# A change to a kernel

A Trainium2 kernel in Tile. Each change is traced through the code before it is run; then its result is given, and at the end why.

## The inputs

From the reference program:

~~~python
D_MODEL = 1024
BATCH = 1
SEQ = 128
DEPTH = 1
DEC_BATCH = 1
DEC_SEQ = 512
PAST_LEN = 256
GRID_W = 64
ML_HEADS = 4
ML_HEAD_DIM = D_MODEL // ML_HEADS
ML_WIDTH = ML_HEADS * ML_HEAD_DIM
DA_HEADS = 8
DA_HEAD_DIM = D_MODEL // (2 * DA_HEADS)
DA_V_DIM = 2 * DA_HEAD_DIM
DA_QK_WIDTH = 2 * DA_HEADS * DA_HEAD_DIM
DA_WIDTH = DA_HEADS * DA_V_DIM
D_FF = 2816
N_MOD = 9
N_GATE_COLS = 4 * ML_HEADS
CHUNK = 128
Q_BLOCK = 128
ROPE_BASE = 10000.0
EPS = 1e-6
IN_SIZES = (ML_WIDTH, ML_WIDTH, ML_WIDTH, ML_WIDTH, N_GATE_COLS,
            DA_QK_WIDTH, DA_QK_WIDTH, DA_WIDTH, D_MODEL, D_MODEL)
D_IN = 4 * ML_WIDTH + N_GATE_COLS + 2 * DA_QK_WIDTH + DA_WIDTH + 2 * D_MODEL
kernel_name = 'diffusion_hybrid_mlstm_diffattn_step'
~~~

The reference program's inputs, by name, type and shape:

~~~text
x_prompt: float32 [1, 128, 1024]
x_sample: float32 [1, 512, 1024]
c: float32 [1, 1024]
cache_k: float32 [1, 1, 256, 8, 2, 64]
cache_v: float32 [1, 1, 256, 8, 128]
state_C: float32 [1, 1, 2, 4, 256, 256]
state_n: float32 [1, 1, 2, 4, 256]
state_m: float32 [1, 1, 2, 4]
c_ctx: float32 [1024]
w_ada: float32 [1, 1024, 9216]
b_ada: float32 [1, 9216]
g_norm: float32 [1, 3, 1024]
ffn1_w1: float32 [1, 1024, 2816]
ffn1_w3: float32 [1, 1024, 2816]
ffn1_w2: float32 [1, 2816, 1024]
ffn2_w1: float32 [1, 1024, 2816]
ffn2_w3: float32 [1, 1024, 2816]
ffn2_w2: float32 [1, 2816, 1024]
w_in: float32 [1, 1024, 9232]
b_gate: float32 [1, 16]
g_qn: float32 [1, 64]
g_kn: float32 [1, 64]
lam_q1: float32 [1, 64]
lam_k1: float32 [1, 64]
lam_q2: float32 [1, 64]
lam_k2: float32 [1, 64]
g_sub: float32 [1, 128]
g_mh: float32 [1, 4, 256]
w_br_m: float32 [1, 1024, 1024]
w_br_d: float32 [1, 1024, 1024]
w_out: float32 [1, 1024, 1024]
~~~

## The kernel

This version passes the check below. Parts that the changes do not touch are left out, as marked.

~~~python
from contextlib import ExitStack, contextmanager
import concourse.bass as bass
import concourse.tile as tile
from concourse import mybir
from concourse._compat import with_exitstack
F32 = mybir.dt.float32
F32R = mybir.dt.float32r
BF16 = mybir.dt.bfloat16
AF = mybir.ActivationFunctionType
ALU = mybir.AluOpType
AX = mybir.AxisListType
PSUM = bass.MemoryType.PSUM
# ... lines 13 to 18 left out
HALF = T // 2
KT = D // 128
FB = F // 256
EPS = 1e-6
# ... lines 23 to 26 left out
def tile_trunk(ctx: ExitStack, tc: tile.TileContext, a: dict):
    nc = tc.nc
    vec = nc.vector
    as_written = [False]
    def placed(ins):
        if as_written[0] is in_row:
            i = ins.ins
            if i.engine in in_row:
                tc.add_manual_dep(
                    i, in_row[i.engine].name, mybir.DependencyInfo(mybir.DependencyClass.NoSync, mybir.DependencyReason.DATA),
                    reason="written",
                )
            in_row[i.engine] = i
        elif as_written[0]:
            tc.keep_in_program_order(ins)
        return ins
    def act(*args, **kw):
        return placed(nc.scalar.activation(*args, **kw))
    def tt(eng, out, in0, in1, op):
        return placed(eng.tensor_tensor(out=out, in0=in0, in1=in1, op=op))
    def stt(out, in0, scalar, in1, op0, op1):
        return placed(vec.scalar_tensor_tensor(out=out, in0=in0, scalar=scalar, in1=in1, op0=op0, op1=op1))
    def ts(out, in0, s1, op0, s2=None, op1=None):
        if s2 is None:
            placed(vec.tensor_scalar(out=out, in0=in0, scalar1=s1, scalar2=None, op0=op0))
        else:
            placed(vec.tensor_scalar(out=out, in0=in0, scalar1=s1, scalar2=s2, op0=op0, op1=op1))
    in_row = {}
    @contextmanager
    def written():
        was, as_written[0] = as_written[0], in_row
        yield
        as_written[0] = was
# ... lines 60 to 67 left out
    cp = ctx.enter_context(tc.tile_pool(name="const", bufs=1))
    rawp = ctx.enter_context(tc.tile_pool(name="raw", bufs=2))
# ... lines 70 to 101 left out
    scale = cp.tile([128, 3, KT, 2], F32, name="scale")
# ... lines 103 to 112 left out
    def split_into(h, lo, src, raw=None):
        raw = load_raw(src) if raw is None else raw
# ... lines 115 to 123 left out
        mm(ps, lh, rh, start=first, stop=False)
        mm(ps, lh, rl, start=False, stop=False)
        mm(ps, ll, rh, start=False, stop=last)
# ... lines 127 to 129 left out
        def tile(self, shape, dtype, tag, name):
            i = self.order.pop(0)
            self.order.append(i)
            return self.pool.tile(shape, dtype, tag=f"b{i}", name=name)
    def newton_rsqrt(y, v, tmp):
        stt(tmp, y, -0.5, y, ALU.mult, ALU.mult)
        tt(vec, tmp, tmp, v, ALU.mult)
        stt(y, tmp, 1.5, y, ALU.add, ALU.mult)
    def rstd_of(pool, ss, inv_n, shape, tag, bufs=1, ytag=None, ybufs=1):
        v = pool.tile(shape, F32, tag=tag + "v", name="rv", bufs=bufs)
        y = pool.tile(shape, F32, tag=ytag or tag + "y", name="ry", bufs=max(bufs, ybufs))
        t = pool.tile(shape, F32, tag=tag + "t", name="rt", bufs=bufs)
        ts(v, ss, inv_n, ALU.mult, EPS, ALU.add)
        act(t, v, AF.Ln)
        act(y, t, AF.Exp, scale=-0.5)
        newton_rsqrt(y, v, t)
        return y
    class Stats:
# ... lines 148 to 151 left out
        def add(self, d):
            xs = self.x[d][:, half(self.hf)]
            self.n += 1
            if self.n == 1:
                act(self.acc, xs, AF.Square)
                return
            tag, bufs = ("nsq", 2) if self.hf else ("nt", 2) if self.n < KT else ("nrv", 1)
            sq = self.tmp.tile([128, HALF], F32, tag=tag, name="nsq", bufs=bufs)
            self.at_act = act(sq, xs, AF.Square)
            if self.n < KT:
                self.at_vec = tt(vec, self.acc, self.acc, sq, ALU.add)
            else:
                self.end = sq
        def rstd(self, psum):
            ps = psum.tile([128, 512], F32, tag="mm", name="ps_ss")
# ... lines 167 to 190 left out
        return psum.tile([128, 512], F32, tag="mm", name="ps_f")[:, :HALF]
    class Granule:
# ... lines 193 to 195 left out
            self.raw = rawp.tile([128, 2048], F32, tag="raw", name="raw")[:, : 512 * self.nk].rearrange("p (k n) -> p k n", n=256)
# ... lines 197 to 200 left out
        def parts(self, fp):
            nk, raw = self.nk, self.raw
            lo, hi = raw[:, :, 0:128], raw[:, :, 128:256]
            B, C = self.two(fp, "B", 1024, 2), self.two(fp, "C", 512, 3)
# ... lines 205 to 215 left out
        def sums(self):
            nk = self.nk
            t = self.two(wp, "w", 2048, None)
            flat = self.raw.rearrange("p k n -> p (k n)")
            act(t[0], flat, AF.Copy)
            self.split_at = tt(vec, t[1], flat, t[0].bitcast(F32), ALU.subtract).ins
            for i, o in ((S1, 0), (S3, 128), (A22, 256 * nk), (S2, 256 * nk + 128)):
                self.w[i] = [[w[:, o + 256 * k : o + 256 * k + 128] for k in range(nk)] for w in t]
    class Whole(Granule):
        def split(self, fp=None, t=None):
# ... lines 226 to 231 left out
            else:
                B, C = ([fp.tile([128, m], F32R, tag=tag + c, name="w" + tag, bufs=b) for c in "HL"] for tag, m, b in (("B", 1024, 2), ("C", 512, 3)))
# ... lines 234 to 245 left out
    class Winograd:
        begun = None
        def operand_sums(self, pair):
# ... lines 249 to 268 left out
            def low(i, r):
                kh, hf = places[i][0]
                ks = slice(2 * r, 2 * r + 2)
                next_of_vec(SS[i][:, 1, ks], a[r][kh][hf], SS[i][:, 0, ks].bitcast(F32), ALU.subtract)
# ... lines 273 to 290 left out
        def copy_of(self, p, tag, bufs=1, **kw):
# ... lines 292 to 294 left out
        def products(self, work, between, then=(), ahead=None, prepared=False, narrow=0):
# ... lines 296 to 306 left out
            for i, (gr, A, done, used) in enumerate(work):
# ... lines 308 to 322 left out
                X, Y, Z = acc_tile(psum), acc_tile(psum), acc_tile(psum)
# ... lines 324 to 361 left out
        def add(self, p, u):
            t = self.tmp.tile([128, HALF], F32, tag="nrt", name="t")
            tt(vec, t, p, u, ALU.add)
            return t
    class HalfStep(Winograd):
# ... lines 367 to 392 left out
        def store_g(self, SO, b):
# ... lines 394 to 397 left out
            for tag, c0, c1 in (("gA", 0, 4), ("gB", 4, 7)):
                if c0 < n:
# ... lines 400 to 403 left out
                    def store(g=g, c0=c0, c1=c1):
                        for i in range(2):
                            nc.sync.dma_start(out=self.g_dram[c0:c1, :, i, b, :].rearrange("s p n -> p s n"), in_=g[:, i].bitcast(F32))
# ... lines 407 to 415 left out
        def up_done(self, b):
            box = {}
# ... lines 418 to 434 left out
            def f(raw):
                n = b1 - b0
                for h in range(2):
                    ins = dma(raw[:, h * n : (h + 1) * n], self.w2[b0:b1, :, h, 256 * j : 256 * j + 256].rearrange("b p n -> p b n"))
                return ins.ins
# ... lines 440 to 445 left out
        def run_first(self, x, gate, final, between, ahead, freed):
# ... lines 447 to 458 left out
            second = down[0][1].load
# ... lines 460 to 545 left out
        def run(self, x, gate, final, ahead, aside, add_pair):
# ... lines 547 to 556 left out
            second = down[1].load
# ... lines 558 to 640 left out
        def tile(self, behind=None):
            self.n -= 1
            n, (raw, junk) = self.todo.pop(0), self.next.pop(0)
            ct = 16 + n
            with ExitStack() as st:
                if behind is not None:
                    st.enter_context(tc.issue_after(behind.ins))
                for v in range(2):
                    placed(vec.tensor_tensor_reduce(
                        out=junk, in0=raw, in1=self.csil[:, v, :], op0=ALU.mult, op1=ALU.add, scale=1.0, scalar=0.0,
                        accum_out=mod[:, ct, v : v + 1],
                    ))
            self.fetch()
            m = n // 8
            self.left[m] -= 1
            if self.left[m] == 0:
                j = slice(16 + 8 * m, 24 + 8 * m)
                tt(vec, mod[:, j, :], mod[:, j, :], b_ada[:, j, None].to_broadcast([128, 8, 2]), ALU.add)
                if m in self.then:
                    self.then[m]()
# ... lines 661 to 663 left out
    with ExitStack() as ph:
        fp = ph.enter_context(tc.tile_pool(name="ffn1", bufs=1))
        psum = Banks(ph.enter_context(tc.tile_pool(name="ps1", bufs=1, space=PSUM)))
# ... lines 667 to 674 left out
        class Opening:
# ... lines 676 to 682 left out
                t = psum.tile([128, 512], F32, tag="mm", name=name)
# ... lines 684 to 692 left out
                    fp.tile([128, 1024], F32R, tag="B" + c, name="sq", bufs=2)[:, : 2 * HALF].bitcast(F32).rearrange("p (d n) -> p d n", d=2)
# ... lines 694 to 706 left out
            def add_squares(self, hf, r):
                sq = self.sq[r]
# ... lines 709 to 721 left out
            def divide(self, hf, r, n=2, at=0):
                xs = x_all[:, 2 * r + at : 2 * r + at + n, half(hf)]
                tt(vec, xs, xs, self.rs[hf][:, None, :].to_broadcast([128, n, HALF]), ALU.mult)
            def product(self, k):
                raw = self.raw.pop(k)
                ps = psum.tile([128, 512], F32, tag="mm", name="ps_a")
# ... lines 728 to 740 left out
                ps = psum.tile([128, 512], F32, tag="mm", name="ps_at")
# ... lines 742 to 758 left out
        raws = [rawp.tile([128, 2048], F32, tag="raw", name="raw") for _ in range(2)]
# ... lines 760 to 790 left out
        psum.order = [4, 5, 6]
# ... lines 792 to 815 left out
        psum.order = [0, 1, 2, 3, 4, 5, 6, 7]
        first = acc()
        psum.order = [4, 5, 6]
        for k in range(KT):
            def ahead(k=k):
# ... lines 821 to 828 left out
                elif k % 2 == 0 and k + 2 < KT:
                    start.divide(0, (k + 2) // 2)
# ... lines 831 to 834 left out
            step(first, k, 0, ahead)
# ... lines 836 to 852 left out
        gated = [hs.work.pop(0)[2] for _ in range(2)]
        whole = [Whole(4, gr.fetch) for gr in hs.up[:2]]
        for w in whole:
            w.load()
        hs.begin_gated(0)
        psum.order = [4, 5, 6, 7, 0, 1, 2, 3]
        second = acc()
        w1 = [fp.tile([128, n], F32R, tag=tag, name="w" + tag, bufs=bufs) for tag, n, bufs in (("gA", 2048, 1), ("gB", 2048, 1))]
        for k in range(KT):
            if k + 2 < KT:
                if k in (1, 3):
                    start.divide(1, (k + 3) // 2)
                start.norm(1, k + 2)
            step(second, k, 1)
            if k == 5:
                whole[0].split(t=[((0, 2048, w1[0]),), ((0, 2048, w1[1]),)])
                hs.up[2].load()
                silu_table()
                for f in range(2):
                    hs.gate_plain(f, 0, (first[f, 0], first[f, 1]))
        end, at_act = start.at_vec, hs.at_act
        as_written[0] = False
        for f in range(2):
            hs.gate_plain(f, 1, (second[f, 0], second[f, 1]))
# ... lines 877 to 882 left out
        whole_units(whole[0], gated[0], ((0, 1), (1, 1), (0, 0), (1, 0)))
        with tc.issue_after(end.ins), tc.issue_after(at_act.ins):
            third, fourth = hs.operand_sums(lambda r: x_all[:, 2 * r : 2 * r + 2, :])
        whole[1].split()
        hs.up[3].load()
        hs.store_g(hs.SO, 0)
        whole_units(whole[1], gated[1], ((0, 0), (1, 0), (0, 1), (1, 1)))
        with tc.issue_after(end.ins), tc.issue_after(at_act.ins):
            hs.work[0][0].parts(fp)
            hs.work[0][0].sums()
        columns = Columns(56)
        columns.then = {
            0: lambda: ts(half_m[:, 0], m_of(2), 0.5, ALU.mult), 2: lambda: scale_of(1, 4), 5: lambda: scale_of(2, 7),
            6: lambda: ts(half_m[:, 1], m_of(8), 0.5, ALU.mult),
        }
        def load_columns(src):
            raw = ada_p[0].tile([128, D], F32, tag="raw", name="raw_a", bufs=2)
# ... lines 900 to 914 left out
        box = {}
        places = []
        def add_pair(g):
            ps = slice(2 * g, 2 * g + 2)
            nc.gpsimd.dma_start(out=box["x"][1][:, ps, :], in_=a["x"][:, ps, :], accum_op=ALU.add)
# ... lines 920 to 927 left out
        def modulation(i, at):
            adds(i, at)
            if i < 20:
# ... lines 931 to 934 left out
                elif at and i == 18:
                    csil = fp.tile([128, 2, D], F32, tag="gB", name="csil")
                    places.append(csil)
                    dma(csil, csil_dram.partition_broadcast(128))
                    ada.close()
                    box["x"] = residual()
            elif at or 20 < i < 24 or i >= 28:
                if (i, at) == (20, 1):
# ... lines 943 to 946 left out
                    raws.insert(0, raws.pop())
# ... lines 948 to 952 left out
        def load_columns_down(src):
            raws.append(raws.pop(0))
# ... lines 955 to 957 left out
        def resid():
            box["l"] = [box["x"][1][:, d, :] for d in range(KT)]
            return box["l"]
        def to_mixing(d, hf):
            if not stats:
                stats.extend(Stats(box["l"], h, ntmp) for h in range(2))
            stats[hf].add(d)
            if d % 2:
                dma(x_dram[:, d - 1 : d + 1, half(hf)], box["x"][1][:, d - 1 : d + 1, half(hf)])
# ... lines 967 to 969 left out
        def norm2(psum, hf):
            rs = stats[hf].rstd(psum)
            xa, (hH, hL), shift = box["x"][1], hh2, m_of(3)
            for g in range(4):
                xs = xa[:, 2 * g : 2 * g + 2, half(hf)]
                tt(vec, xs, xs, rs[:, None, :].to_broadcast([128, 2, HALF]), ALU.mult)
                for d in (2 * g, 2 * g + 1):
                    for s0, s1, j in SEGS[hf]:
                        xd, sc, sh = xa[:, d, s0:s1], scale[:, 1, d, j : j + 1], shift[:, d, j : j + 1]
                        act(hH[:, d, s0:s1], xd, AF.Identity, scale=sc, bias=sh)
                        if hf == 0:
                            act(xd, xd, AF.Identity, scale=sc, bias=sh)
                        else:
                            ts(xd, xd, sc, ALU.mult, sh, ALU.add)
                ins = tt(vec, hL[:, 2 * g : 2 * g + 2, half(hf)], xs, hH[:, 2 * g : 2 * g + 2, half(hf)].bitcast(F32), ALU.subtract)
            return ins.ins
        class Now:
            def __getitem__(self, d):
                return box["l"][d]
        x = Now()
        hs.run_first(resid, half_m[:, 0], to_mixing, lambda i, at: modulation(i + 2, at), third, freed)
    x_stack = box["x"][0]
# ... lines 992 to 994 left out
        p = psum.tile([128, 512], F32, tag="mm", name="ps_t")
# ... lines 996 to 1001 left out
        ps = [psum.tile([128, 512], F32, tag="mm", name="ps_t")[:, :256] for _ in jobs]
# ... lines 1003 to 1009 left out
    def feat_unit(psum, w, mt, hf, evac, z=None):
        cs = half(hf)
        p = psum.tile([128, 512], F32, tag="mm", name="ps_p")
# ... lines 1013 to 1021 left out
    class Fill:
# ... lines 1023 to 1028 left out
        def granule(self, src, units):
            self.q.append([src, units, None, None])
        def pair(self, srcs, units):
            for half in range(2):
                self.q.append([(srcs, half), units if half else None, None, None])
# ... lines 1034 to 1036 left out
            raw = rawp.tile([128, 2048], F32, tag="raw", name="raw")
# ... lines 1038 to 1041 left out
        def place(self, i):
# ... lines 1043 to 1048 left out
            self.live.append(key)
            return [pool.tile([128, 2048], F32R, tag=key + t, name="w" + t) for t in "HL"]
        def high(self, i):
            if i < len(self.q) and self.q[i][2] is None:
# ... lines 1053 to 1058 left out
                act(h, raw, AF.Copy)
                self.lows.append(lambda: tt(vec, lo, raw, h.bitcast(F32), ALU.subtract))
                return True
        def low(self):
            if self.lows:
                self.lows.pop(0)()
                return True
        def prefetch(self, i):
            self.high(i)
            while i == 0 and self.low():
                pass
# ... lines 1070 to 1078 left out
        def one(self):
            if not self.q:
                return
            first = self.q[0]
            wide = first[1] is None
            g = self.q[1] if wide else first
# ... lines 1085 to 1087 left out
            if wide and len(g[1]) % 2:
                self.high(1)
                while self.low():
                    pass
            if self.eager:
                self.prefetch(1)
                self.low()
            cost, f = g[1].pop(0)
            f((first[2], g[2]) if wide else g[2])
            if wide and len(g[1]) <= 1 or not g[1]:
                self.live.pop(0)
# ... lines 1099 to 1107 left out
        def slot(self, least=1, weight=1.0):
            self.due += self.rate * weight
            while self.q and (least > 0 or self.due > 1.4):
                self.one()
                least -= 1
        def drain(self, keep=0):
            while len(self.q) > keep:
# ... lines 1115 to 1118 left out
        at = [None]
# ... lines 1120 to 1132 left out
    def feat_units(psum, evac, z=None):
# ... lines 1134 to 1154 left out
    att = ExitStack()
    qk = att.enter_context(tc.tile_pool(name="qk", bufs=1))
    ps_s = att.enter_context(tc.tile_pool(name="ps2s", bufs=1, space=PSUM))
    banks, wide_ps = ExitStack(), []
    psum = banks.enter_context(tc.tile_pool(name="ps2", bufs=5, space=PSUM))
    fill = Fill()
    def gate_products():
        raw = load(rawp, [128, KT, 128], a["w_g"], tag="raw", name="wg_raw")
        wgH = wide_p.tile([128, KT, 128], F32R, tag="BH", name="wgH", bufs=2)
        wgL = wide_p.tile([128, KT, 128], F32R, tag="BL", name="wgL", bufs=2)
        act(wgH, raw, AF.Copy)
# ... lines 1166 to 1171 left out
    def gate_rows(gt, ps):
# ... lines 1173 to 1183 left out
        act(e, e, AF.Exp, scale=-1.0)
        act(e, e, AF.Ln, bias=1.0)
# ... lines 1186 to 1191 left out
        vec.tensor_tensor_scan(out=b[0:4], data0=keep[0:4], data1=lf[0:4], initial=0.0, op0=ALU.mult, op1=ALU.add)
        vec.tensor_tensor_scan(out=b[32:36, ::-1], data0=keep[32:36, ::-1], data1=lf[32:36, ::-1], initial=0.0, op0=ALU.mult, op1=ALU.add)
        yield
        tt(vec, u, ig, b, ALU.subtract)
        A, M = keep, lf
        vec.memset(A, 0.0)
        vec.tensor_copy(A[0:32, 128:512:128], b[0:32, 127:511:128])
        vec.tensor_copy(A[32:64, 127:511:128], b[32:64, 128:512:128])
        vec.memset(M, 0.0)
        yield
        for d0, fl in ((0, False), (32, True)):
            r = slice(d0, d0 + 4)
            for c0, c1, init in ((0, 512, m0[r, 0:1]), (512, 640, 0.0)):
# ... lines 1205 to 1207 left out
                vec.tensor_tensor_scan(out=v(M), data0=v(A), data1=v(u), initial=init, op0=ALU.add, op1=ALU.max)
# ... lines 1209 to 1222 left out
        act(dc, dc, AF.Exp)
# ... lines 1224 to 1226 left out
        ts(nM, M, -1.0, ALU.mult)
# ... lines 1228 to 1232 left out
        def r3(t):
            return t.rearrange("p (c t) -> p c t", c=5)
        tt(vec, r3(e), r3(u), Ml[:, :, None].to_broadcast([64, 5, 128]), ALU.subtract)
        act(QA[64:128], e, AF.Exp)
        tt(vec, r3(ig), r3(nM), MP[:, :, None].to_broadcast([64, 5, 128]), ALU.add)
        act(QB[0:64], ig, AF.Exp)
        tt(vec, b, nM, b, ALU.subtract)
        ts(b, b, 87.0, ALU.min)
        act(QB[64:128], b, AF.Exp)
# ... lines 1242 to 1245 left out
        Q_at[0] = j, load(ap, [128, T], qq_dram[:, j, :], tag="asq", name="QQ")
    def gate_cols():
        j, Q = Q_at[0]
        for i0, n in ((0, 4), (4, 1)):
            p = psum.tile([128, 4, 128], F32, tag="mm", name="ps_c")
            for i in range(n):
                tr(p[:, i, :], Q[:, (i0 + i) * 128 : (i0 + i + 1) * 128], ident)
            vec.tensor_copy(
                cols[:, i0 : i0 + n, 2 * j : 2 * j + 2, :].rearrange("p i q (d h) -> p i (q d) h", d=2),
                p[:, :n].rearrange("p i (b c) -> p i b c", c=32)[:, :, :, 0:4],
            )
    def rope_place(of):
        if not late_p:
# ... lines 1259 to 1307 stand in the diff
        def make():
            v_tok[pr] = t = ap.tile([128, 7, 256], F32, tag="vtok", name="v_tok", bufs=2)
            nc.sync.dma_start(out=t[:, 4:6, :], in_=a["cache_v"][:, :, pr * 256 : (pr + 1) * 256])
            def evac(p, i):
                act(t[:, i if i < 4 else 6, :], p, AF.Copy)
                if i == 4:
                    nc.sync.dma_start(out=a["new_v"][:, pr * 256 : (pr + 1) * 256], in_=t[:, 6, :])
            return evac
        return a["w_dv"][pr], make
    class Head:
        def __init__(self, hd):
            self.hd = hd
            self.pr, self.h = divmod(hd, 2)
# ... lines 1321 to 1324 left out
        def pack_queries(self):
            hs = slice(self.h * 128, (self.h + 1) * 128)
            qv = q_tok[self.pr][:, :, hs].rearrange("p t (c d) -> p t c d", c=2)
            self.qpk = ap.tile([128, 5, 4, 64], F32R, tag="pk", name="qpk", bufs=2)
            act(self.qpk[:, :, 0::3, :], qv, AF.Copy)
            tt(vec, self.qpk[:, :, 1:3, :], qv, self.qpk[:, :, 0::3, :].bitcast(F32), ALU.subtract)
        def pack_keys(self):
            hs = slice(self.h * 128, (self.h + 1) * 128)
            kv = self.kv = k_tok[self.pr][:, :, hs].rearrange("p t (c d) -> p t c d", c=2)
            self.kpk = ap.tile([128, 5, 4, 64], F32R, tag="pk", name="kpk", bufs=2)
            for i in range(2):
                self.at_act = act(self.kpk[:, :, i::2, :], kv, AF.Copy)
        def turn_features(self, pk, dst, key, ev):
            for i0, n in ((0, 2), (2, 2), (4, 1)):
                p = psum.tile([128, 2, 2, 128], F32R, tag="mm", name="ps_qkT")
# ... lines 1340 to 1345 left out
        def queries(self):
# ... lines 1347 to 1350 left out
            self.turn_features(self.qpk, self.qT, False, lambda o, i: act(o, i, AF.Copy))
            self.kp2 = ap.tile([128, 5, 4, 64], F32R, tag="pk", name="kp2", bufs=2)
            for i in range(2):
                self.at_vec = tt(vec, self.kp2[:, :, i::2, :], self.kv, self.kpk[:, :, i::2, :].bitcast(F32), ALU.subtract)
            ck = load(ap, [128, 2, 256], a["cache_kd"][:, self.hd], tag="asq", name="ck")
            act(self.kH[:, :, 512:768], ck, AF.Copy)
            tt(vec, self.kL[:, :, 512:768], ck, self.kH[:, :, 512:768].bitcast(F32), ALU.subtract)
        def keys(self, part):
            if part == 0:
                self.turn_features(self.kpk, self.kH, True, lambda o, i: vec.tensor_copy(o, i))
            else:
                self.turn_features(self.kp2, self.kL, True, lambda o, i: act(o, i, AF.Copy))
        def scores(self, qi):
# ... lines 1364 to 1381 left out
            placed(vec.tensor_reduce(out=mn, in_=sv, axis=AX.X, op=ALU.min))
            self.s[qi] = sv, 768 if qi < 4 else 128, mn, sm, rc
        def soft(self, qi):
# ... lines 1385 to 1387 left out
            for c, p in enumerate((p0, p1)):
                self.exp = act(p[:, :w], sv[:, c, :], AF.Exp, bias=mn[:, c : c + 1], scale=-1.0, accum_out=sm[:, c : c + 1])
            self.s[qi] = p0, p1, w, sm, rc
        def mix(self, qi):
            p0, p1, w, sm, rc = self.s[qi]
            r = ap.tile([128, 1], F32, tag="r", name="r", bufs=2)
            placed(vec.reciprocal(rc, sm))
# ... lines 1395 to 1397 left out
        def turn(self, qi):
# ... lines 1399 to 1401 left out
            for k0 in range(0, nk, 4):
                n = min(4, nk - k0)
                p = psum.tile([128, 4, 128], F32, tag="mm", name="ps_wT")
                for k in range(n):
                    tr(p[:, k, :], p0[:, (k0 + k) * 128 : (k0 + k + 1) * 128], ident)
                act(wT[:, k0 : k0 + n, :], p[:, :n, :], AF.Copy)
            self.s[qi] = (wT, rc)
        def values(self, qi):
            wT, rc = self.s.pop(qi)
            nk = 6 if qi < 4 else 1
            p = psum.tile([128, 512], F32, tag="mm", name="ps_o")
            p = p[:, :128]
            for k in range(nk):
                kk = k if qi < 4 else 6
                mm(p, wT[:, k, :], v_tok[self.pr][:, kk, self.h * 128 : (self.h + 1) * 128], start=k == 0, stop=k == nk - 1)
            ts(self.ao[:, qi, :], p, rc[:, 0:1], ALU.mult)
        def finish_norm(self):
            ao = self.ao
            sq = ap.tile([128, 5, 128], F32, tag="asq", name="asq")
            act(sq, ao, AF.Square)
            ss = ap.tile([128, 5], F32, tag="ass", name="ass")
            vec.tensor_reduce(out=ss, in_=sq, axis=AX.X, op=ALU.add)
            rs = rstd_of(ap, ss, 1.0 / 128, [128, 5], "ao")
            tt(vec, ao, ao, rs[:, :, None].to_broadcast([128, 5, 128]), ALU.mult)
        def finish(self):
            aT = ap.tile([128, T], F32, tag="asq", name="aT")
            for i0, n in ((0, 4), (4, 1)):
                p = psum.tile([128, 4, 128], F32, tag="mm", name="ps_aT")
                for i in range(n):
                    tr(p[:, i, :], self.ao[:, i0 + i, :], ident)
                act(aT[:, i0 * 128 : (i0 + n) * 128], p.rearrange("p a b -> p (a b)")[:, : n * 128], AF.Copy, scale=gs[0])
            nc.sync.dma_start(out=aT_dram[:, self.hd, :], in_=aT)
    def gate_evac(dst, g, pool):
        def f(p, mt, hf):
            t = pool().tile([128, HALF], F32, tag="stage", name="stage", bufs=2)
            act(t, p, AF.Copy)
            nc.sync.dma_start(out=dst[:, 2 * g + mt, half(hf)], in_=t)
# ... lines 1439 to 1441 left out
    def begin_pools():
        gates.close()
        late_p.append(att.enter_context(tc.tile_pool(name="late", bufs=1, reuse_waits="tile")))
        fill.spare = late_p[0]
# ... lines 1446 to 1451 left out
        t = rawp.tile([128, 2048], F32, tag="raw", name="raw_a")
# ... lines 1453 to 1461 left out
    def v_evac(h):
        def f(p, i):
            t = ap.tile([128, HALF], F32, tag="stage", name="stage", bufs=2)
            act(t[:, 0:256], p, AF.Copy)
            nc.sync.dma_start(out=v_dram[h][:, i, :], in_=t[:, 0:256])
        return f
    def feature(src, evac):
        fill.granule(src, lambda: feat_units(psum, evac()))
    def token(project):
        src, make = project
        fill.granule(src, lambda: tok_units(psum, make()))
    def values_of(h):
        token((a["w_mv"][h], lambda: v_evac(h)))
    def wide(*projects):
        fill.pair([src for src, _ in projects], lambda: wide_units(psum, [make() for _, make in projects]))
    def queries_of_memory(h):
        def evac(p, mt, hf):
            t = ap.tile([128, HALF], F32, tag="stage", name="stage", bufs=2)
            act(t, p, AF.Copy, scale=0.0625)
            nc.sync.dma_start(out=mq_dram[:, 2 * h + mt, half(hf)], in_=t)
        feature(a["w_mq"][h], lambda: evac)
# ... lines 1483 to 1487 left out
        feature(a["w_mk"][h], lambda: evac)
    def last_keys():
        mkT[3] = pair("k", 3, "mkT")
        return lambda p, mt, hf: act(mkT[3][:, mt, half(hf)], p, AF.Copy)
    def projections(pr):
        wide(project_k(pr), project_q(pr))
    def memory_values(h):
        return a["w_mv"][h], lambda: v_evac(h)
    def gate_unit(src, dst, g, pool):
        feature(src[g], lambda: gate_evac(dst, g, pool))
    attention, memory = (lambda: ap), (lambda: mp)
    token(project_v(0))
    token(project_k(1))
# ... lines 1501 to 1510 stand in the diff
    queries_of_memory(3)
    values_of(3)
    feature(a["w_mk"][3], last_keys)
    gate_unit(a["w_gm"], gm_dram, 3, memory)
    gate_unit(a["w_gd"], gd_dram, 3, memory)
    class Of:
        def __init__(self, kh, hf):
            self.k0, self.cs = 4 * kh, half(hf)
        def __getitem__(self, at):
            return (hH, hL)[at[1]][:, self.k0 + at[2], self.cs]
    class Gates(Winograd):
        at_sigmoid = None
        def __init__(self, fp, tmp, psum):
# ... lines 1524 to 1529 left out
            for src, dst, g, f in gate[:4] + o[:1] + rest[:1] + o[1:2] + rest[1:] + o[2:3] + gate[4:5] + o[3:] + gate[5:]:
                gr = Granule(4, lambda raw, src=src[g]: dma(raw, src))
                if f == self.query:
                    gr.scaled = dict(scale=0.0625)
                self.work.append([gr, lambda i: self.ops[i], self.done(dst, g, f), lambda i: None])
        def place_of_fourth(self):
            return self.fp.tile([128, 2, 4, HALF], F32R, tag="s6", name="S")
        def plain(self, t, p, u):
            if u is None:
                act(t, p, AF.Copy)
            else:
                self.at_vec = tt(vec, t, p, u, ALU.add)
        def query(self, t, p, u):
            if u is None:
                act(t, p, AF.Copy, scale=0.0625)
            else:
                self.at_vec = stt(t, p, 0.0625, u, ALU.mult, ALU.add)
        def opening(self, t, p, u):
            if self.at_sigmoid is None:
                with tc.issue_after(at_rope[0].ins):
# ... lines 1550 to 1555 left out
            def f(mt, hf, p, u):
                t = self.tmp.tile([128, HALF], F32, tag=("nsq", "nt")[mt], name="g_out", bufs=2)
                out(t, p, u)
                nc.sync.dma_start(out=dst[:, 2 * g + mt, half(hf)], in_=t)
            return f
    ropes, tabs, nlam, gs, rope_p = [], [], [None], [None], [None]
    wide = ExitStack()
    wide_p = wide.enter_context(tc.tile_pool(name="wide", bufs=1))
    G = Gates(wide_p, ntmp, psum)
    (src_q, e_q), (src_k, e_k) = project_q(0, ropes.append), project_k(0, ropes.append)
    e_q, e_k = e_q(), e_k()
    with tc.issue_after(stats[0].at_act.ins), tc.issue_after(stats[0].at_vec.ins):
        w_q = split_w(src_q)
    with tc.issue_after(stats[1].at_act.ins), tc.issue_after(stats[1].at_vec.ins):
        w_k = split_w(src_k)
    def norm2_second(k):
        if k == 2:
            box["normed"] = norm2(psum, 1)
    tok_group(psum, [(w_q, 0, e_q), (w_q, 1, e_q)], norm2_second)
    tok_group(psum, [(w_k, 0, e_k), (w_k, 1, e_k)], lambda k: None)
    with tc.issue_after(box["normed"]):
# ... lines 1577 to 1582 stand in the diff
        third, fourth = G.operand_sums(lambda r: box["x"][1][:, 2 * r : 2 * r + 2, :])
        third()
        fourth()
    x_stack.close()
    tok_group(psum, [(w_k, i, e_k) for i in (2, 3, 4)], lambda k: None)
    for k in range(KT):
        for hf in range(2):
            gate_step(hf, k)
    G.work[1][0].load()
    of_rows = []
    def tables():
        of_rows.append(load(qk, [128, 1], a["b_gate"], name="b_g"))
        of_rows.append(load(qk, [64, 1], a["state_m"], name="m0"))
        tab0 = rope_p[0].tile([128, 4, 4, 64], F32, tag="pk", name="tab0", bufs=2)
        cosT, sinT, lamv = tab0[:, 0], tab0[:, 1], tab0[:, 2]
        g_q, g_k = (load(qk, [128, 64], a[n].partition_broadcast(128), name=n) for n in ("g_qn", "g_kn"))
        ts(g_q, g_q, -0.125, ALU.mult)
# ... lines 1600 to 1602 left out
        gs[0] = load(qk, [128, 1], a["g_sub"], name="gs")
        ts(gs[0], gs[0], 1.0 - LAM_INIT, ALU.mult)
        ldot = qk.tile([128, 2], F32, name="ldot")
        for i in range(2):
            vec.tensor_tensor_reduce(
                out=tab0[:, 3, i, :], in0=lamv[:, 2 * i, :], in1=lamv[:, 2 * i + 1, :], op0=ALU.mult, op1=ALU.add,
                scale=1.0, scalar=0.0, accum_out=ldot[:, i : i + 1],
            )
        lexp = qk.tile([128, 2], F32, name="lexp")
        act(lexp, ldot, AF.Exp)
        nlam[0] = qk.tile([128, 1], F32, name="nlam")
        stt(nlam[0], lexp[:, 1:2], -LAM_INIT, lexp[:, 0:1], ALU.add, ALU.subtract)
        for nm, g in (("q", g_q), ("k", g_k)):
            A = qk.tile([128, 4, 64], F32, name="ropeA" + nm)
            B = qk.tile([128, 4, 64], F32, name="ropeB" + nm)
            gsw = tab0[:, 3, 2, :]
            tt(vec, A, cosT, g[:, None, :].to_broadcast([128, 4, 64]), ALU.mult)
            vec.tensor_copy(gsw.rearrange("p (h s j) -> p h s j", s=2, j=16), g.rearrange("p (h s j) -> p h s j", s=2, j=16)[:, :, ::-1, :])
            tt(vec, B, sinT, gsw[:, None, :].to_broadcast([128, 4, 64]), ALU.mult)
            tabs.append((A, B, g))
    early = ExitStack()
    rope_p[0] = early.enter_context(tc.tile_pool(name="early", bufs=1, side="right", reuse_waits="tile"))
    def between(i, at):
# ... lines 1626 to 1635 left out
        elif (i, at) == (len(G.work) - 2, 0):
            fill.q[0][3] = load_raw(fill.q[0][0])
        elif (i, at) == (len(G.work) - 1, 1):
            natural_log_exp()
            fill.prefetch(0)
        if (i, at) in IN_GATES:
# ... lines 1642 to 1649 left out
    psum = att.enter_context(tc.tile_pool(name="ps2m", bufs=4, space=PSUM, reuse_waits="tile"))
    wide_ps.append(att.enter_context(tc.tile_pool(name="ps2w", bufs=1, space=PSUM, reuse_waits="tile")))
    ap = att.enter_context(tc.tile_pool(name="att", bufs=1, reuse_waits="tile"))
    rope_p[0] = ap
    gt = gates.enter_context(tc.tile_pool(name="gates", bufs=1))
    heads[0].pack()
    fill.units(3)
    heads[0].queries()
    fill.units(2)
    heads[0].keys(0)
    fill.units(2)
    heads[0].keys(1)
    with tc.issue_after(heads[0].at_vec.ins), tc.issue_after(heads[0].at_act.ins):
        rows = gate_rows(gt, ps_g)
        next(rows)
    fill.units(2)
    fill.eager = False
    ROWS = {(0, 0): 1, (1, 0): 1, (1, 1): 1, (2, 0): 2}
    def aside(hd, qi, part):
        if hd == 0:
            for _ in range(ROWS.get((qi, part), 0)):
# ... lines 1671 to 1677 stand in the diff
            gate_cols()
    two, one = (1, 1), (1, 0)
    UNITS = {hd: (two, one, two, one, one, (1, 1, 1)) for hd in range(7)}
    UNITS[0] = (two, two, two, two, one, (1, 1, 1))
    UNITS[7] = (two, one, one, one, (0, 0), (0, 0))
# ... lines 1683 to 1688 stand in the diff
                H.scores(qi)
                if qi > 0:
                    H.turn(qi - 1)
                H.soft(qi)
            aside(hd, qi, 0)
            fill.units(n[0])
            with written():
                H.mix(qi)
            if late is not None:
                late()
                late = None
            if qi > 0:
# ... lines 1701 to 1706 stand in the diff
            if (hd, qi) == (0, 2):
                begin_pools()
            fill.units(n[1])
            with written():
                fill.ahead()
        n = UNITS[hd][-1]
        with written():
            H.turn(4)
        if hd < 7:
            N = heads[hd + 1]
            N.queries()
            fill.units(n[0])
            with written():
# ... lines 1720 to 1722 left out
            fill.units(n[1])
            N.keys(1)
            with written():
                fill.ahead()
            fill.units(n[2])
            late = H.finish
        else:
            fill.eager = True
            fill.units(1)
            H.values(4)
            H.finish_norm()
            fill.drain(3)
            with written():
                H.finish()
    att.close()
    fill.spare = None
# ... lines 1739 to 1745 left out
    mp = ml.enter_context(tc.tile_pool(name="ml", bufs=1, reuse_waits="tile"))
    psum = ml.enter_context(tc.tile_pool(name="ps3", bufs=8, space=PSUM, reuse_waits="tile"))
    mask = load(mp, [128, 2, 128], a["mask"], name="mask")
    fill.pace(0.8, 1)
    class Memory:
# ... lines 1751 to 1753 left out
        def load(self, fetch=nc.sync.dma_start):
# ... lines 1755 to 1764 left out
            with ExitStack() as st:
              if h == 1:
                st.enter_context(tc.issue_after(mem[0].at_P.ins))
              for d in range(2):
                tt(vec, self.P[:, :, d, :], self.P[:, :, d, :], mask[:, d, None, :].to_broadcast([128, 5, 128]), ALU.add)
# ... lines 1770 to 1773 left out
        def prep(self, i):
# ... lines 1775 to 1777 left out
            p = psum.tile([128, 512], F32, tag="mm", name="ps_k")
            for dt in range(2):
                tr(p[:, dt * 128 : (dt + 1) * 128], k[:, dt, tok], ident)
            act(self.ktok[:, i, :], p[:, 0:256], AF.Copy)
            p = psum.tile([128, 512], F32, tag="mm", name="ps_st")
# ... lines 1783 to 1785 left out
            for d in range(2):
                act(self.P[:, i, d, :], self.P[:, i, d, :], AF.Exp, bias=cols[:, i, 0, 4 * d + h : 4 * d + h + 1])
            self.at_P = tt(vec, self.P[:, i], p[:, None, :].to_broadcast([128, 2, 128]), self.P[:, i], ALU.mult)
        def cell(self, i, d, accumulate, inter, update):
            h = self.h
            hd = 4 * d + h
            va, hs, C = self.va, self.hs, self.C[d]
            p1 = psum.tile([128, 512], F32, tag="mm", name="ps_n1")
# ... lines 1794 to 1797 left out
            if inter:
                p2 = psum.tile([128, 512], F32, tag="mm", name="ps_n2")
# ... lines 1800 to 1803 left out
                self.nums.append(act(num, p2, AF.Copy, scale=cols[:, i, 2, hd : hd + 1]))
                tt(vec, num, p1, num, ALU.add)
            if update:
                wv_ = mp.tile([128, 258], F32, tag="wv", name="wv", bufs=2)
                act(wv_, va[:, i, :], AF.Copy, scale=cols[:, i, 1, hd : hd + 1])
# ... lines 1809 to 1812 left out
                for dt in range(2):
                    p3 = psum.tile([128, 512], F32, tag="mm", name="ps_u")
                    p3 = p3[:, :258]
                    mm(p3, self.ktok[:, i, dt * 128 : (dt + 1) * 128], wv_, start=True, stop=True)
                    if inter:
                        stt(new[:, dt, :], C[:, dt, :], decay[:, 32 * d + h, i : i + 1], p3, ALU.mult, ALU.add)
                    else:
                        act(new[:, dt, :], p3, AF.Copy)
# ... lines 1821 to 1825 left out
            ts(den, num[:, 256:257], cols[:, i, 3, hd : hd + 1], ALU.max)
# ... lines 1827 to 1830 left out
            else:
                act(hs[:, i, :], num[:, 0:256], AF.Copy, scale=den)
# ... lines 1833 to 1836 left out
        def stats(self):
            ss = mp.tile([128, 5], F32, tag="hss", name="hss")
            for i in range(5):
                junk = mp.tile([128, 256], F32, tag="hjunk", name="hjunk")
                act(junk, self.hs[:, i, :], AF.Square, accum_out=ss[:, i : i + 1])
            self.rs = rstd_of(mp, ss, 1.0 / 256, [128, 5], "hs")
        def finish(self, i):
            hs, so = self.hs, self.so
            stt(hs[:, i, :], hs[:, i, :], self.rs[:, i : i + 1], self.g, ALU.mult, ALU.mult)
            p = psum.tile([128, 512], F32, tag="mm", name="ps_hT")
# ... lines 1847 to 1850 left out
            if self.h == 3:
                for dt in range(2):
                    z = zHL[6 + dt]
                    act(z[0][:, tok], so[:, dt, tok], AF.Copy)
# ... lines 1855 to 1857 left out
    def split_part(src, dst):
        act(dst[:, 0], src, AF.Copy)
# ... lines 1860 to 1862 left out
    def attended():
# ... lines 1864 to 1871 left out
        aHL.append(split_part(attended.raw[:, k % 3], t))
# ... lines 1873 to 1884 left out
    with written():
        fill.units(3)
    for i in range(5):
        mem[0].prep(i)
        fill.slot(0, 0.5)
    for h in range(4):
        m = mem[h]
        later = [[] for _ in range(10)]
        if h < 3:
            mem[h + 1].load()
            for i in range(5):
                later[3 + i].append(lambda i=i: mem[h + 1].prep(i))
        if h > 0:
            for i in range(5):
                later[4 + i].append(lambda i=i: mem[h - 1].finish(i))
        if h == 3:
            for k in range(KT):
                later[2 + k].append(attended)
        later[9].append(m.gate)
        steps = [(s, 0, s >= 2, True, s < 3) if d == 0 else (3 - s, 1, s >= 2, True, s < 3) for s in range(4) for d in range(2)]
        steps += [(4, d, d == 1, False, True) for d in range(2)]
        for n, (st, then) in enumerate(zip(steps, later)):
# ... lines 1907 to 1911 left out
            for f in then:
                f()
            fill.slot(0)
        m.stats()
    fill.drain()
# ... lines 1917 to 1920 left out
    def gate_of(src, g, mt, hf, **kw):
        if (mt, hf) == (0, 0):
            sig[0] = kw.pop("pool").tile([128, 2, T], F32, name="sig", **kw)
# ... lines 1924 to 1927 left out
        def f(p, mt, hf):
            t = gate_of(gd_dram, g, mt, hf, pool=mp, tag=("ktok", "P", "va", "hs")[g], bufs=2)
            ml_vec[0] = tt(vec, y1[g][:, mt, half(hf)], p, t, ALU.mult)
        return f
    ml_vec = [None]
    for g in range(4):
        fill.granule(a["w_brd"][g], feat_units(psum, d_evac(g), aHL))
    for i in range(5):
        with ExitStack() as st:
            if i == 0:
                st.enter_context(tc.issue_after(mem[3].nums[-2].ins))
            fill.one()
        mem[3].finish(i)
    for k in range(6):
        if k % 3 == 0:
            raw = load(rawp, [128, 3, T], zT_dram[:, k : k + 3, :], tag="raw", name="z_raw")
        act(zH[:, k], raw[:, k % 3], AF.Copy)
        tt(vec, zL[:, k], raw[:, k % 3], zH[:, k].bitcast(F32), ALU.subtract)
    turn = ["ktok", "so"]
    def load_columns_so(src):
        turn.append(turn.pop(0))
# ... lines 1949 to 1953 left out
    for k in range(11):
        fill.one()
# ... lines 1956 to 1959 left out
    psum = Banks(ctx.enter_context(tc.tile_pool(name="ps4", bufs=1, space=PSUM, reuse_waits="tile")))
    tmp = ctx.enter_context(tc.tile_pool(name="tmp", bufs=1))
# ... lines 1962 to 1964 left out
    with tc.tile_pool(name="gate", bufs=1, reuse_waits="tile") as gp:
        junk = gp.tile([128, D], BF16, name="junk")
        turn = [2, 3]
        def load_columns_pair(src):
            turn.append(turn.pop(0))
# ... lines 1970 to 1975 left out
        def m_evac(g):
            def f(p, mt, hf):
                cs = half(hf)
                t = gp.tile([128, HALF], F32, tag="ym", name="ym", bufs=3)
                tt(vec, t, p, gate_of(gm_dram, g, mt, hf, pool=gp, tag="sig", bufs=2), ALU.mult)
                ml_vec[0] = tt(vec, t, t, y1[g][:, mt, cs], ALU.add)
                d = 2 * g + mt
                act(yH[:, d, cs], t, AF.Copy)
                tt(vec, yL[:, d, cs], t, yH[:, d, cs].bitcast(F32), ALU.subtract)
            return f
        for g in range(4):
            fill.granule(a["w_brm"][g], feat_units(psum, m_evac(g), zHL))
        for g in range(2):
            nc.sync.dma_start(out=x_pairs[g], in_=x_dram[:, 2 * g : 2 * g + 2, :])
        fill.units(2)
        while fill.q:
            fill.units(2)
# ... lines 1993 to 2000 left out
    fp = out.enter_context(tc.tile_pool(name="out", bufs=1))
# ... lines 2002 to 2009 left out
    W.append(split_w(a["w_out"][2], fp, "w2"))
    raw = load_raw(a["w_out"][3])
    t = [in_pools["q"].tile([128, 1024], F32R, tag=f"q{i}", name="wo") for i in range(4)]
    for i in range(2):
        r = raw[:, i * 1024 : (i + 1) * 1024]
        act(t[i], r, AF.Copy)
        tt(vec, t[2 + i], r, t[i].bitcast(F32), ALU.subtract)
    W.append((Halves(t[0], t[1]), Halves(t[2], t[3])))
# ... lines 2018 to 2032 left out
    def normed(hf):
        if hf == 0:
            natural_log_exp()
        rs = st[hf].rstd(psum)
        c0 = hf * HALF
        shift = m_of(6)
        for g in range(4):
            xs = x_pairs[g][:, :, half(hf)]
            tt(vec, xs, xs, rs[:, None, :].to_broadcast([128, 2, HALF]), ALU.mult)
            for d in (2 * g, 2 * g + 1):
                for s0, s1, j in SEGS[hf]:
                    xd, sc, sh = x[d][:, s0:s1], scale[:, 2, d, j : j + 1], shift[:, d, j : j + 1]
                    act(hs.hh(d, hf)[0][:, s0 - c0 : s1 - c0], xd, AF.Identity, scale=sc, bias=sh)
                    if hf == 0:
                        act(xd, xd, AF.Identity, scale=sc, bias=sh)
                    else:
                        ts(xd, xd, sc, ALU.mult, sh, ALU.add)
# ... lines 2050 to 2056 left out
    hs.fp = ctx.enter_context(tc.tile_pool(name="ffn2", bufs=1, reuse_waits="tile"))
# ... lines 2058 to 2079 left out
        raw = pair("k", 2, "raw_a").rearrange("p a t -> p (a t)")[:, :D]
# ... lines 2081 to 2138 left out
    at = 0
# ... lines 2140 to 2216 left out
~~~

## The check

Each version is built for the chip and then run in the instruction-level simulator with its race detector on. The run must end, and the outputs must be finite and agree with the reference within bounds. A version can fail by a data race, a semaphore race, a deadlock, NaN or inf, wrong values, a read of memory that it has not written, or a refusal by the build. The simulator fills memory that was never written with NaN and refuses most reads of bytes that still belong to an earlier tile. Tile gives a tile its slot at its first write; tiles of one tag take their slots in the order in which the code first writes them, while other ready work may be reordered; a deadlock over slots is found when the kernel is built. The race detector takes semaphore waits and drains, with what follows from them, as order. Queue order serves between TensorE's matmuls and transposes, except in the row-tile case below; on another engine it does not order a compute instruction's write after an earlier compute instruction's read, whatever the distance. It also counts as data races, when nothing orders them, two engines on one PSUM bank and 32-partition quadrant, reads included; two matmuls from different row tiles of one tiling mode into one bank and quadrant; and two Pool instructions in which different Q7 cores both read or both write the same 16 partitions, the cores being counted from each operand's start partition. A wait on an engine's compute instruction covers its earlier compute instructions. Most reads of SBUF or PSUM bytes last written under another tensor's name are refused, padding included.

## Change 1, to the kernel above

~~~diff
--- before.py
+++ after.py
@@ -1259,49 +1259,87 @@
             return rope_p[0].tile([128, 5, 256], F32, tag="pk", name="rope", bufs=2)
         return late_p[0].tile([128, 5, 256], F32, tag="rope", name="rope")
     at_rope = [None]
-    def qk_norm_rope(raw, tab):
+    def rope_steps(raw, tab, then=lambda: None):
         A, B, g = tab
-        sq = rope_place("q")
-        act(sq, raw, AF.Square)
-        ss = rope_p[0].tile([128, 20], F32, tag="ss", name="ss", bufs=2)
-        vec.tensor_reduce(out=ss, in_=sq.rearrange("p t (g d) -> p (t g) d", d=64), axis=AX.X, op=ALU.add)
-        rs = rstd_of(rope_p[0], ss, 1.0 / 64, [128, 20], "qk")
-        r3 = raw.rearrange("p t (g d) -> p (t g) d", d=64)
-        tt(vec, r3, r3, rs[:, :, None].to_broadcast([128, 20, 64]), ALU.mult)
-        sw = rope_place("k")[:, 0:4]
-        at_rope[0] = act(
-            sw.rearrange("p t (b s j) -> p (t b) s j", s=2, j=16),
-            raw[:, 0:4, :].rearrange("p t (b s j) -> p (t b) s j", s=2, j=16)[:, :, ::-1, :],
-            AF.Copy,
-        )
-        s4 = sw.rearrange("p t (g d) -> p t g d", d=64)
-        q4 = raw[:, 0:4, :].rearrange("p t (g d) -> p t g d", d=64)
-        tt(vec, s4, s4, B[:, :, None, :].to_broadcast([128, 4, 4, 64]), ALU.mult)
-        tt(vec, q4, q4, A[:, :, None, :].to_broadcast([128, 4, 4, 64]), ALU.mult)
-        tt(vec, raw[:, 0:4, :], raw[:, 0:4, :], sw, ALU.add)
-        p3 = raw[:, 4, :].rearrange("p (g d) -> p g d", d=64)
-        tt(vec, p3, p3, g[:, None, :].to_broadcast([128, 4, 64]), ALU.mult)
+        box = {}
+        def square():
+            box["sq"] = rope_place("q")
+            act(box["sq"], raw, AF.Square)
+        def sums():
+            box["v"], box["t"], box["y"], ss = (
+                rope_p[0].tile([128, 20], F32, tag="qk" + n, name="qk" + n, bufs=2) for n in ("v", "t", "y", "ss")
+            )
+            placed(vec.tensor_reduce(out=ss, in_=box.pop("sq").rearrange("p t (g d) -> p (t g) d", d=64), axis=AX.X, op=ALU.add))
+            ts(box["v"], ss, 1.0 / 64, ALU.mult, EPS, ALU.add)
+        def root():
+            act(box["t"], box["v"], AF.Ln)
+            act(box["y"], box["t"], AF.Exp, scale=-0.5)
+        def divide():
+            newton_rsqrt(box["y"], box["v"], box["t"])
+            r3 = raw.rearrange("p t (g d) -> p (t g) d", d=64)
+            tt(vec, r3, r3, box["y"][:, :, None].to_broadcast([128, 20, 64]), ALU.mult)
+        def swap():
+            box["sw"] = rope_place("k")[:, 0:4]
+            at_rope[0] = act(
+                box["sw"].rearrange("p t (b s j) -> p (t b) s j", s=2, j=16),
+                raw[:, 0:4, :].rearrange("p t (b s j) -> p (t b) s j", s=2, j=16)[:, :, ::-1, :],
+                AF.Copy,
+            )
+        def by_sine():
+            s4 = box["sw"].rearrange("p t (g d) -> p t g d", d=64)
+            tt(vec, s4, s4, B[:, :, None, :].to_broadcast([128, 4, 4, 64]), ALU.mult)
+        def by_cosine():
+            q4 = raw[:, 0:4, :].rearrange("p t (g d) -> p t g d", d=64)
+            tt(vec, q4, q4, A[:, :, None, :].to_broadcast([128, 4, 4, 64]), ALU.mult)
+        def add():
+            tt(vec, raw[:, 0:4, :], raw[:, 0:4, :], box["sw"], ALU.add)
+            p3 = raw[:, 4, :].rearrange("p (g d) -> p g d", d=64)
+            tt(vec, p3, p3, g[:, None, :].to_broadcast([128, 4, 64]), ALU.mult)
+            then()
+        return [square, sums, root, divide, swap, by_sine, by_cosine, add]
+    def qk_norm_rope(*args):
+        for f in rope_steps(*args):
+            f()
+    rotations = []
+    def rotate():
+        if not rotations:
+            return False
+        first, second = rotations[0], rotations[1] if len(rotations) > 1 else []
+        had, left = len(first), len(second)
+        with written():
+            if not (had == 4 and left == 7):
+                first.pop(0)()
+            if left == 8 and had in (5, 6) or left in (5, 6, 7) and left >= had + 2 or left == 7 and had == 4:
+                second.pop(0)()
+            if not first:
+                rotations.pop(0)
+        return True
     q_tok, k_tok, v_tok = {}, {}, {}
-    def project_q(pr, now=lambda f: f()):
+    def project_q(pr, now=None):
         def make():
             q_tok[pr] = t = (ap if pr % 2 else qk).tile([128, 5, 256], F32, tag="qtok", name="q_tok")
             def evac(p, i):
                 act(t[:, i, :], p, AF.Copy)
                 if i == 4:
-                    now(lambda: qk_norm_rope(t, tabs[0]))
+                    if now:
+                        now(lambda: qk_norm_rope(t, tabs[0]))
+                    else:
+                        rotations.append(rope_steps(t, tabs[0]))
             return evac
         return a["w_dq"][pr], make
-    def project_k(pr, now=lambda f: f()):
+    def project_k(pr, now=None):
         def make():
             t = (ap if pr % 2 else qk).tile([128, 5, 256], F32, tag="ktok", name="k_tok")
             k_tok[pr] = t
             def evac(p, i):
                 act(t[:, i, :], p, AF.Copy)
-                def whole():
-                    qk_norm_rope(t, tabs[1])
+                def store():
                     nc.sync.dma_start(out=a["new_k"][:, pr * 256 : (pr + 1) * 256], in_=t[:, 4, :])
                 if i == 4:
-                    now(whole)
+                    if now:
+                        now(lambda: qk_norm_rope(t, tabs[1], store))
+                    else:
+                        rotations.append(rope_steps(t, tabs[1], store))
             return evac
         return a["w_dk"][pr], make
     def project_v(pr):
@@ -1501,10 +1539,10 @@
     token(project_q(1))
     wide(project_v(1), memory_values(0))
     projections(2)
-    queries_of_memory(1)
     wide(project_v(2), memory_values(1))
     projections(3)
     wide(project_v(3), memory_values(2))
+    queries_of_memory(1)
     keys_of_memory(1)
     queries_of_memory(2)
     keys_of_memory(2)
@@ -1577,6 +1615,7 @@
         ps_g, gate_step = gate_products()
     heads = [Head(hd) for hd in range(8)]
     gates = ExitStack()
+    psum.tile([128, 512], F32, tag="mm", name="ps_turn")
     tok_group(psum, [(w_q, i, e_q) for i in (2, 3, 4)], lambda k: None)
     G.work[0][0].load()
     with tc.issue_after(box["normed"]):
@@ -1671,7 +1710,11 @@
                 next(rows, None)
         if part == 0:
             with written():
-                fill.low()
+                split = fill.low()
+            if not split:
+                rotate()
+        else:
+            rotate()
         if part == 1 and hd == 1 and qi in (1, 2):
             gate_load(qi - 1)
         if part == 0 and hd == 1 and qi in (2, 3):
@@ -1683,6 +1726,7 @@
     late = None
     for hd in range(8):
         H = heads[hd]
+        odd = hd % 2
         for qi in range(5):
             n = UNITS[hd][qi]
             with written():
@@ -1701,6 +1745,8 @@
                 with written():
                     H.values(qi - 1)
             if qi == 3 and hd < 7:
+                while odd and rotate():
+                    pass
                 with written():
                     heads[hd + 1].pack()
             aside(hd, qi, 1)
~~~

### Trace

1. The hunks, in order.
(a) `qk_norm_rope` becomes eight closures from `rope_steps`: square, sums, root, divide, swap, by_sine, by_cosine, add. Its tags are now `qkv`, `qkt`, `qky`, `qkss`, each `[128, 20]` F32 with `bufs=2`.
(b) `rotations` and `rotate()` run one or two steps under `written()`.
(c) `project_q` and `project_k` either call `now` or append to `rotations`. The `new_k` store becomes the `then` of `add`.
(d) `queries_of_memory(1)` moves behind `wide(project_v(3), memory_values(2))`.
(e) An unused `psum.tile(..., name="ps_turn")` is created in pool `ps2`, tag `mm`, 5 buffers.
(f) `aside` calls `rotate()` at part 0 when `fill.low()` did nothing, and always at part 1.
(g) `odd = hd % 2`, and a drain loop before `heads[hd + 1].pack()` when `odd`.

2. Arithmetic of the steps. The old code computed v = ss/64 + EPS, t = Ln v, y = Exp(-0.5 t), a Newton step, then the product. The new `sums`, `root` and `divide` do the same with the same `newton_rsqrt` arguments. `swap` writes the reversed halves, `by_sine` multiplies `sw`, `by_cosine` multiplies the raw rows, and `add` joins them and scales row 4. Each value is read only after the step that writes it. `swap` reads raw after `divide` and before `by_cosine` overwrites it, a dependence Tile tracks. The values stay the same.

3. New names. `box["sq"]` is set in `square` and popped in `sums`. `v`, `t`, `y` are set in `sums`; `sw` in `swap`. `ss` is written by the reduce before `ts` reads it; `t` and `y` are written in `root` before Newton. No read comes before its writer. Three tags gain a buffer of 80 bytes, padded to 96, so 288 bytes more per pool. The total of pool `att` cannot be formed from the printed lines.

4. `now` path. For pair 0, `ropes.append` collects lambdas. They read `tabs[...]` when called, so the empty list at definition does no harm. `qk_norm_rope(t, tabs[1], store)` passes `store` as `then`, and it runs after the row-4 scaling. In the queued path `tabs[0]` is indexed at evacuation, long after `tables()` is defined for the gate phase.

5. Is the single `rope` slot of `late_p` safe when two rotations interleave? By hand, lengths (had, left):
(8,8) square1; (7,8) sums1; (6,8) root1 and square2; (5,7) divide1 and, as 7 >= 5+2, sums2; (4,6) swap1 and root2; (3,5) by_sine1 and divide2; (2,4) by_cosine1; (1,4) add1, popped; then the second alone at 4: swap2 to add2.
First writes of `rope`: sq1, sq2, sw1, sw2. sq1 is last read in sums1, before square2. sq2 is last read in sums2, before swap1. sw1 ends in add1, before swap2. Each release precedes the next writer in text.

6. What if the second arrives late? At (5,8): divide1 and square2, giving (4,7). There the guard `not (had == 4 and left == 7)` holds swap1 back and `left == 7 and had == 4` runs sums2, giving (4,6). At (4,8) only swap1 runs, and square2 waits until the first is gone. So sq2 is never live under sw1; the guard is what closes this.

7. The small tags with `bufs=2`: at most two rotations are between sums and divide. A third cannot start, since only `rotations[0]` and `[1]` are touched, and the first has finished `divide` before it leaves.

8. Before `begin_pools` at `(0, 2)`, `rope_place` uses tag `pk` with `bufs=2`, shared with `qpk`, `kpk`, `kp2`. Can this lock? Units before the loop: 3+2+2+2 = 9. If tokens hold five units each, v0 is done and k1 has one left, so k1's rotation appears at qi 0 and `square` runs at qi 0 part 1. If no split intervenes: sums qi1p0, root qi1p1, divide qi2p0, swap qi2p1, still in `pk`. Then `heads[1].pack()` at qi 3 writes qpk and kpk; kpk would need sw's slot, released by `add` at qi4p0.

9. Following that case: in ACT order kpk then waits on `add`. On DVE between the pack and `add` stand the `qpk` subtraction (its producer is ahead of kpk, on the sq slot, free since sums), by_cosine and the minimum of scores(4). The minimum needs PE results and scores banks, whose earlier readers soft(2) and soft(3) are ahead of kpk. None of these needs an ACT instruction behind kpk, so `add` proceeds and kpk follows.

10. A cycle could come from a `fill.low()` at qi 4 part 0 whose `high` was written behind kpk, pushing `add` behind it on DVE. But one skipped rotate earlier, from any split before qi 2, moves `swap` past `begin_pools` onto `rope`. Which occurs depends on `ahead`, `units` and `place`, whose lines are left out. This remains the riskiest spot without being shown to fail.

11. Are the pair's tensors complete at the pack that reads them? For hd 1, 3, 5 the `while odd and rotate()` loop empties the list before `heads[hd + 1].pack()`, which starts a new `pr`. For even hd the next head has the same `pr`, already drained or made through `ropes`. At hd 7 nothing is left. The loop ends, since each call removes at least one step: the blocked state (4,7) pops the second instead.

12. Moving `queries_of_memory(1)` later brings projections(3) and the values earlier in the fill, so nothing that attention needs is delayed. `mq_dram` for head 1 is still written in the same queue, before the memory phase loads it. The `Fill` pairing works on adjacent entries and `pair` still appends two halves.

13. `ps_turn` is never written, so it takes no slot and no instruction touches its bank; nothing reads it.

14. Engines: squares, Ln, Exp and copies on ScalarE, the rest on VectorE, all SBUF. The Trainium skill warns that a same-engine read after a write on VectorE needs a semaphore; Tile tracks those accesses and supplies it. `written()` adds only order edges, along text order.

15. Weighing: the slot rules of `rotate()` were walked through and hold for simultaneous and late arrival. The riskiest new access is `sw` in shared tag `pk` across `heads[1].pack()`; the DVE order in step 9 closes its plain case. The forecast is a pass, with a deadlock as the main alternative.

Verdict before the run: it passes the check (chance of passing: 68 in 100).

### Result

The version passed the check.

## Why change 1 passed

A near version deadlocked:

~~~text
DeadlockException: Deadlock detected!
Tile v_tok_8264 (needed by I-8265, InstDMACopy from kernel.py::1349) is waiting for a slot of tag 'vtok' of pool 'att' (bufs=2); all of that tag's slots are held by v_tok_6682, v_tok_7380.
Tile raw_7436 (needed by I-7437, InstDMACopy from kernel.py::75) is waiting for a slot of tag 'raw' (without tag= or offset=, a tile's tag is its name) of pool 'raw' (bufs=2); all of that tag's slots are held by raw_7205, raw_7348.
Tile kp2_7520 (needed by I-7521, InstTensorTensor from kernel.py::46) is waiting for a slot of tag 'pk' of pool 'att' (bufs=2); all of that tag's slots are held by kpk_7410, qpk_7407.
[cut]
~~~

From that version to this one:

~~~diff
--- before.py
+++ after.py
@@ -1303,17 +1303,16 @@
     rotations = []
     def rotate():
-        had = len(rotations[0]) if rotations else 0
-        ran = False
+        if not rotations:
+            return False
+        first, second = rotations[0], rotations[1] if len(rotations) > 1 else []
+        had, left = len(first), len(second)
         with written():
-            if rotations:
-                rotations[0].pop(0)()
-                ran = True
-            if len(rotations) > 1:
-                left = len(rotations[1])
-                if left >= had + 2 and left != 4:
-                    rotations[1].pop(0)()
-            if rotations and not rotations[0]:
+            if not (had == 4 and left == 7):
+                first.pop(0)()
+            if left == 8 and had in (5, 6) or left in (5, 6, 7) and left >= had + 2 or left == 7 and had == 4:
+                second.pop(0)()
+            if not first:
                 rotations.pop(0)
-        return ran
+        return True
     q_tok, k_tok, v_tok = {}, {}, {}
     def project_q(pr, now=None):
~~~

The weak place is the single `rope` slot of `late_p`, written first by `square` and again by `swap` of each rotation. The deciding rule comes from the code and the check: a tag's tiles are first written in code order, and `written()` adds same-engine edges in text order.

In the near version, `left >= had + 2 and left != 4` let the second rotation start at (4,8): `swap` of the first, then `square` of the second. That `square` must wait for `sw`, which is last read in the first's `add`. The next call, (3,7), writes `by_sine` of the first and then `sums` of the second. `sums` needs that `square`, yet stands on VectorE ahead of `by_cosine` and `add`. This is a cycle. Starting at (3,8) closes one too, through (2,7).

The passing line `left == 8 and had in (5, 6)` refuses those starts. A start at (5,8) leads to (4,7), where `not (had == 4 and left == 7)` holds `swap` until `sums` has read `sq`; then (4,6) runs `swap` and `root`.

The printed message names only `vtok`, `raw` and `pk`; `kp2_7520` waits behind `kpk_7410` and `qpk_7407`. These are likely queues stalled behind the cycle. `rope` is not in the uncut part, and the offset at which the second rotation arrived is not printed.

On a chip. No chip run of this version is shown, and a pass in the simulator leaves that open.

The trace in hindsight. Step 6 decided it: it walked (5,8) and (4,8) correctly. Its close, "the guard is what closes this", is false as the whole reason: the guard acts only at (4,7), while (4,8) and (3,8) are closed by `had in (5, 6)`. Step 15 ranked `sw` in `pk` across `heads[1].pack()` as the main risk; the replaced lines show it was the start rule of the second rotation, on `rope`. The (8,8) walk of step 5 recounts correctly, and the near version runs it identically, so only late arrival separates the two. Steps 8 to 10 rested on a guess of five units per token and on left-out `Fill` lines; the pass settles that no slot cycle arises there in this build. Step 12 also leaned on left-out lines.

To carry over. When two step lists share a one-slot tag and are interleaved in a fixed per-engine order, run every arrival offset, not just simultaneous arrival, and check that no step needing the second's tile is written ahead of the step that frees the first's.
